# A change to a kernel

A Trainium2 kernel in Tile for eight cores. Each change is traced through the code before it is run; then its result is given, and at the end why.

## The inputs

From the reference program:

~~~python
D_MODEL = 1024
BATCH = 1
SEQ = 512
DEPTH = 2
GRID_W = 64
CTX_LEN = 256
FOUR_GROUPS = 4
FOUR_GC = D_MODEL // 8
FOUR_WIDTH = FOUR_GROUPS * FOUR_GC
NA_HEADS = 8
NA_HEAD_DIM = D_MODEL // 16
NA_WIDTH = NA_HEADS * NA_HEAD_DIM
NA_WIN_ROWS = 8
NA_WIN_COLS = 16
POOL_SIZES = (2, 4, 8, 16)
POOL_GC = D_MODEL // len(POOL_SIZES)
MLP_HIDDEN = 4 * D_MODEL
N_MOD = 6
RMS_EPS = 1e-6
N_EVEN = (DEPTH + 1) // 2
N_ODD = DEPTH // 2
kernel_name = "hybrid_fnet_natten_pool_dit_block"
_drawn_inputs = setup_float32
def setup_float32(seed: int = 0) -> dict:
    key = jax.random.key(0)
    ks = jax.random.split(key, 20)
    f32 = jnp.float32
    n = lambda k, s: jax.random.normal(k, s, f32)
    return {
        "x": n(ks[0], (BATCH, SEQ, D_MODEL)),
        "c": n(ks[1], (BATCH, D_MODEL)),
        "ctx": n(ks[2], (BATCH, CTX_LEN, D_MODEL)),
        "c_ctx": n(ks[3], (D_MODEL,)),
        "w_mod": n(ks[4], (DEPTH, D_MODEL, N_MOD * D_MODEL)) * D_MODEL ** -0.5,
        "b_mod": n(ks[5], (DEPTH, N_MOD * D_MODEL)) * 0.02,
        "norm1_g": 1.0 + 0.02 * n(ks[6], (DEPTH, D_MODEL)),
        "norm2_g": 1.0 + 0.02 * n(ks[7], (DEPTH, D_MODEL)),
        "w_in_even": n(ks[8], (N_EVEN, D_MODEL, FOUR_WIDTH + 3 * NA_WIDTH)) * D_MODEL ** -0.5,
        "w_four": n(ks[9], (N_EVEN, FOUR_GROUPS, FOUR_GC, FOUR_GC)) * FOUR_GC ** -0.5,
        "q_norm_g": 1.0 + 0.02 * n(ks[10], (N_EVEN, NA_HEAD_DIM)),
        "k_norm_g": 1.0 + 0.02 * n(ks[11], (N_EVEN, NA_HEAD_DIM)),
        "rpb": 0.1 * n(ks[12], (N_EVEN, NA_HEADS, 2 * NA_WIN_ROWS - 1, 2 * NA_WIN_COLS - 1)),
        "w_out_even": n(ks[13], (N_EVEN, FOUR_WIDTH + NA_WIDTH, D_MODEL)) * (FOUR_WIDTH + NA_WIDTH) ** -0.5,
        "w_pool": n(ks[14], (N_ODD, len(POOL_SIZES), POOL_GC, POOL_GC)) * POOL_GC ** -0.5,
        "pool_scale": 1.0 + 0.1 * n(ks[15], (N_ODD, D_MODEL)),
        "w_mlp1": n(ks[16], (DEPTH, D_MODEL, MLP_HIDDEN)) * D_MODEL ** -0.5,
        "w_mlp2": n(ks[17], (DEPTH, MLP_HIDDEN, D_MODEL)) * MLP_HIDDEN ** -0.5,
    }
def setup_float32(seed=0):
    import zlib
    import numpy as np
    out = dict(_drawn_inputs(seed))
    spreads = {}
    factors = {'norm1_g': 6.137, 'norm2_g': 2.75, 'q_norm_g': 8.0, 'k_norm_g': 8.0, 'rpb': 8.0}
    for name, (base, spread) in spreads.items():
        noise = np.random.default_rng([zlib.crc32(name.encode()), seed]).standard_normal(out[name].shape)
        drawn = base * np.exp(spread * noise) if base else spread * noise
        out[name] = __import__('jax').numpy.asarray(drawn.astype(out[name].dtype))
    for name, factor in factors.items():
        out[name] = (out[name] * factor).astype(out[name].dtype)
    return out
def setup_inputs():
    return {k: jnp.asarray(v).astype(jnp.bfloat16) for k, v in setup_float32(0).items()}
~~~

## The kernel

This version passes the check below. Parts that the changes do not touch are left out, as marked.

~~~python
import math
import numpy as np
import ml_dtypes
import concourse.bass as bass
from concourse import masks, mybir
BF = mybir.dt.bfloat16
F32 = mybir.dt.float32
FH = mybir.dt.float16
AF = mybir.ActivationFunctionType
ALU = mybir.AluOpType
AX = mybir.AxisListType
GROUPS = [list(range(8))]
ALL = ("core_a", "core_b", "hbm")
def input_shard_spec():
    return {
        "x": (None, ALL, None),
        "c": (None, ALL),
        "c_ctx": (ALL,),
        "ctx": (None, ALL, None),
        "w_mod": (None, ALL, None),
        "w_four": (None, ("core_a", "core_b"), None, "hbm"),
        "rpb": (None, ALL, None, None),
        "w_mlp1": (None, None, ALL),
        "w_mlp2": (None, ALL, None),
    }
def _token_order():
    g, r, i = np.meshgrid(np.arange(8), np.arange(8), np.arange(8), indexing="ij")
    return (r * 64 + g * 8 + i).reshape(-1)
WIN_G0 = (0, 1, 3, 4)
def _tables():
# ... lines 31 to 50 left out
    for pid in range(8):
        for gi, w in enumerate((2, 4, 8, 16)):
            for t in range(64):
                tt = pid * 64 + t
                lo, hi = max(tt - w // 2, 0), min(tt + w - w // 2, 512)
                for m in range(lo, hi):
                    pm[pid, (m - pid * 64 + 8) if m - pid * 64 < 64 and m >= pid * 64 else (m - pid * 64 - 64) if m >= pid * 64 else (m - pid * 64 + 80), gi, t] += 1.0 / (hi - lo)
                pm[pid, t + 8, gi, t] -= 1.0
    flip = np.zeros((128, 8))
# ... lines 60 to 67 left out
def kernel(tc, ins, outs):
    nc = tc.nc
    ET = mybir.EngineType
    tables = _tables()
    with tc.sbuf_pool(name="sb", bufs=1) as sb, \
            tc.tile_pool(name="dr", bufs=1, space=bass.MemoryType.DRAM) as dr, \
            tc.psum_pool(name="ps", bufs=7) as pp, \
            tc.psum_pool(name="pw", bufs=1) as pw, \
            tc.manual_schedule(engines={ET.PE, ET.Activation, ET.DVE, ET.SP}):
        _body(tc, nc, ins, outs, tables, sb, dr, pp, pw)
def _body(tc, nc, ins, outs, tables, sb, dr, pp, pw):
# ... lines 79 to 82 left out
    V, A, PE, SP = nc.vector, nc.scalar, nc.tensor, nc.sync
    def T(name, shape, dt=BF, tag=None):
        return sb.tile(shape, dt, name=name, tag=tag or name)
    def PS(name, shape=(128, 512), dt=F32):
        return pp.tile(list(shape), dt, name=name, tag="ps")
    def gate(load, behind):
        tc.add_manual_dep(load.ins, behind.ins.name,
                          mybir.DependencyInfo(mybir.DependencyClass.Sync, mybir.DependencyReason.DATA), reason="load order")
# ... lines 91 to 96 left out
    A.dma_start(out=xe[64:96, :], in_=ins["ctx"][0])
    SP.dma_start(out=cc2[:, 1:2], in_=ins["c_ctx"].rearrange("(p a) -> p a", a=1))
    A.dma_start(out=cc2[:, 0:1], in_=ins["c"].rearrange("a p -> p a"))
    for h in range(2):
        SP.dma_start(out=wm[0][:, h * 1024:h * 1024 + 1024], in_=ins["w_mod"][0, :, h * 1024:h * 1024 + 1024])
    identh = T("identh", [128, 128], FH)
    masks.make_identity(nc, identh[:])
    nc.gpsimd.dma_start(out=small[:, 0:176], in_=small_d[:, 0:176])
    rows = T("rows", [96, 128])
    nc.gpsimd.dma_start(out=rows[:], in_=ins["b_mod"].rearrange("l (m p) -> (l m) p", p=128))
    pid = SP.partition_id()
    rpv = T("rpv", [8, 248])
    rb = ins["rpb"][0, 0]
    nc.gpsimd.dma_start(out=rpv[:], in_=bass.AP(tensor=rb.tensor, offset=rb.offset, ap=[[31, 8], [1, 248]]))
    gains = T("gains", [16, 128])
    nc.gpsimd.dma_start(out=gains[:], in_=ins["norm1_g"].rearrange("l (k p) -> (l k) p", p=128))
    qkg = T("qkg", [64, 2])
    nc.gpsimd.dma_start(out=qkg[:, 0:1], in_=ins["q_norm_g"].rearrange("a p -> p a"))
    nc.gpsimd.dma_start(out=qkg[:, 1:2], in_=ins["k_norm_g"].rearrange("a p -> p a"))
    win = ins["w_in_even"][0]
    w_x = T("w_x", [128, 8, 320])
    pid2 = SP.snap(pid // 2)
    def load_qkv(s):
        return SP.dma_start(out=w_x[:, :, 128 + 64 * s:192 + 64 * s],
                            in_=win[:, bass.ds(pid * 64 + (512 + 512 * s), 64)].rearrange("(k p) f -> p k f", p=128))
    load_qkv(0)
    load_qkv(1)
    def load_f(h):
        wf = win[:, bass.ds(pid2 * 128, 128)].rearrange("(k p) f -> p k f", p=128)
        SP.dma_start(out=w_x[:, 4 * h:4 * h + 4, 0:128], in_=wf[:, 4 * h:4 * h + 4])
    ident = small[:, 0:128]
    flip = small[0:8, 128:136]
    sign = small[:, 136:137]
    sel = small[0:16, 144:176].rearrange("p (j s) -> p j s", s=2)
    dftc = small[:, 176:432].rearrange("p (a b) -> p a b", a=2)
    maskc = small[:, 432:560].rearrange("p (b g i) -> p b g i", b=4, g=4)
    ones = T("ones", [128, 128])
    blk = T("blk", [128, 128])
    wsrc = T("wsrc", [128, 512])
    V.memset(wsrc[:], 0.0)
    wbank = [pw.tile([128, 512], F32, name="wps", tag="wps")]
    def warm(n, src=None):
        wps = wbank[0]
        src = wsrc[:] if src is None else src
        m = src.shape[-1]
        for _ in range(n):
            PE.matmul(wps[:, 0:m], lhsT=src[:, 0:128], rhs=src, start=True, stop=True)
    sendO = T("sendO", [128, 8, 80])
    V.memset(sendO[:, 0, 72:80], 0.0)
    V.memset(sendO[:, 7, 0:8], 0.0)
    PIECES = ((0, 0, 4), (0, 4, 4), (1, 0, 2), (1, 2, 2), (1, 4, 2), (1, 6, 2))
# ... lines 148 to 155 left out
    V.memset(ones[:], 1.0 / 1024)
    V.memset(blk[:], 0.0)
    V.memset(blk[0:64, 0:64], 1.0)
    V.memset(blk[64:128, 64:128], 1.0)
    qT = T("qT", [128, 512], FH)
    kT = T("kT", [128, 512], FH)
    kcT = T("kcT", [128, 256], FH)
    for t_ in (qT, kT, kcT):
        V.memset(t_[64:128, :], 0.0)
    vT = T("vT", [128, 512])
    V.memset(vT[64:128, 256:512], 0.0)
    class Exchanges:
        def __init__(self, cc):
            self.cc, self.n = cc, 0
        def send(self, recv, dst, src, **pattern):
            sem = self.cc.sems[self.n]
            self.n += 1
            inc = self.cc.remote_dma_broadcast_einops(dst, src, remote_sem=sem, **pattern)
            return sem, inc, recv
        def gather(self, recv, dst, src):
            return self.send(recv, dst, src, repeat="R p f -> S p R f")
        def scatter(self, recv, dst, src):
            return self.send(recv, dst, src, rearrange="R p S f -> S p R f")
        def wait(self, sent):
            self.cc.wait_inc(sent[0], sent[1], acquire=[sent[2]])
    def exchanges(recvs):
        return tc.collective(replica_groups=GROUPS, shared_outs=[r_[:] for r_ in recvs], sems=len(recvs))
    sg = T("sg", [128, 2], F32)
    junk = T("junk", [96, 512], tag="sqq")
    junk2 = T("junk2", [96, 512], tag="rkc")
    ssx = T("ssx", [96, 2], F32)
    rsx = T("rsx", [96, 1], F32)
    A.activation(out=junk[:], in_=xe[:, 0:512], func=AF.Square, accum_out=ssx[:, 0:1])
    V.scalar_tensor_tensor(out=junk2[:], in0=xe[:, 512:1024], scalar=1.0, in1=xe[:, 512:1024], op0=ALU.mult,
                           op1=ALU.mult, accum_out=ssx[:, 1:2])
    A.activation(out=sg[:], in_=cc2[:], func=AF.Exp, scale=-1.0)
    V.tensor_tensor(out=rsx[:], in0=ssx[:, 0:1], in1=ssx[:, 1:2], op=ALU.add)
    V.tensor_scalar(out=sg[:], in0=sg[:], scalar1=1.0, scalar2=None, op0=ALU.add)
    A.activation(out=rsx[:], in_=rsx[:], func=AF.Ln, scale=1.0 / 1024, bias=1e-6)
    A.activation(out=rsx[:], in_=rsx[:], func=AF.Exp, scale=-0.5)
    V.reciprocal(out=sg[:], in_=sg[:])
    V.tensor_tensor(out=sg[:], in0=sg[:], in1=cc2[:], op=ALU.mult)
    sc2 = T("sc2", [128, 4])
    xn = T("xn", [96, 1024], FH)
    def scale_xn(q):
        V.tensor_scalar(out=xn[:, q * 512:(q + 1) * 512], in0=xe[:, q * 512:(q + 1) * 512], scalar1=rsx[:, 0:1],
                        scalar2=None, op0=ALU.mult)
    V.tensor_copy(out=sc2[:, 0:2], in_=sg[:])
    scale_xn(0)
    V.tensor_tensor(out=sc2[:, 2:4], in0=sg[:], in1=sc2[:, 0:2], op=ALU.subtract)
# ... lines 206 to 208 left out
    def mods_a(js):
        for j in js:
            PE.matmul(psa[:, j, 0:4], lhsT=wm[0][:, j * 128:(j + 1) * 128], rhs=sc2[:], start=True, stop=True)
    sendA = T("sendA", [128, 16, 2], F32)
    pxn = [PS(f"pxn{q}", [128, 4, 96], FH) for q in range(2)]
    def turn_x(q):
        for k in range(4 * q, 4 * q + 4):
            PE.transpose(pxn[q][:, k % 4, :], xn[:, k * 128:(k + 1) * 128], identh[0:96, 0:96])
# ... lines 217 to 219 left out
    pflip = PS("pflip", [8, 248])
    PE.matmul(pflip[:], lhsT=flip, rhs=rpv[:], start=True, stop=True)
    mods_a(range(8, 16))
    PE.matmul(psa[:, :, 4:6], lhsT=rows[0:16, :], rhs=sel, start=True, stop=True)
    recvA = T("recvA", [128, 8, 32], F32)
    recvX = [T(f"recvX{q}", [128, 8, 2, 64], FH) for q in range(4)]
    recvC = T("recvC", [128, 2, 8, 4, 32], FH)
    with exchanges([recvA] + recvX + [recvC[:, h] for h in range(2)]) as cc:
        ex = Exchanges(cc)
        sendX = [T(f"sendX{q}", [128, 2, 64], FH) for q in range(4)]
        sendC = T("sendC", [128, 8, 32], FH)
        for q in range(4):
            src = pxn[q // 2][:, 2 * (q % 2):2 * (q % 2) + 2, 0:64]
            if q < 2:
                A.activation(out=sendX[q][:], in_=src, func=AF.Copy)
            else:
                V.tensor_copy(out=sendX[q][:], in_=src)
        A.activation(out=rpw[:].rearrange("r (d k) -> r d k", k=8)[:, 16:47, :],
                     in_=pflip[:].rearrange("r (k d) -> r d k", k=8), func=AF.Copy)
        V.tensor_reduce(out=sendA[:], in_=psa[:].rearrange("p j (h s) -> p j s h", s=2), axis=AX.X, op=ALU.add)
        sent_c = A.activation(out=sendC[:, 0:4, :], in_=pxn[0][:, :, 64:96], func=AF.Copy)
        V.tensor_copy(out=sendC[:, 4:8, :], in_=pxn[1][:, :, 64:96])
        def rows_x(d_, s_):
            return ex.gather(d_[:], d_[:].rearrange("p r k t -> p r (k t)"), s_[:].rearrange("p k t -> p (k t)"))
        xs = [rows_x(recvX[0], sendX[0])]
        a = ex.gather(recvA[:], recvA[:], sendA[:].rearrange("p a b -> p (a b)"))
        xs += [rows_x(d_, s_) for d_, s_ in zip(recvX[1:], sendX[1:])]
        xs += [rows_x(recvC[:, h], sendC[:, 4 * h:4 * h + 4]) for h in range(2)]
        for s_ in [a] + xs:
            ex.wait(s_)
# ... lines 250 to 252 left out
    xeT = T("xeT", [128, 8, 80])
    A.activation(out=xeT[:, :, 8:72], in_=pxe[:], func=AF.Copy)
    sendH = T("sendH", [128, 8, 16], tag="gains")
    bcol = T("bcol", [128, 96], F32)
    pst = PS("pst", [128, 96], BF)
    PE.transpose(pst[:], rows[:], ident[0:96, 0:96])
    A.activation(out=bcol[:], in_=pst[:], func=AF.Copy)
    gcol = T("gcol", [128, 40], F32)
    pst1 = PS("pst1", [128, 16], BF)
    PE.transpose(pst1[:], gains[:], ident[0:16, 0:16])
    A.activation(out=gcol[:, 0:16], in_=pst1[:], func=AF.Copy)
    warm(6)
    scr = dr.tile([8, 504], BF, name="scr")
    SP.dma_start(out=scr[:], in_=rpw[:])
    gate(load_qkv(2), sent_c)
    pidv = V.partition_id()
    modA = T("modA", [128, 32], F32)
    V.tensor_reduce(out=modA[:], in_=recvA[:].rearrange("p r f -> p f r"), axis=AX.X, op=ALU.add)
    s0 = scr[:]
    braw = T("braw", [128, 384])
    for hh in range(2):
        src = bass.AP(tensor=s0.tensor, offset=s0.offset + (15 - 8 * hh) * 8, ap=[[504, 8], [-8, 8], [1, 384]])
        SP.dma_start(out=braw[hh * 64:(hh + 1) * 64], in_=src)
    SP.dma_start(out=small[:, 176:560], in_=small_d[:, 176:560])
    load_f(0)
    load_f(1)
    wfo = T("wfo", [128, 64])
    SP.dma_start(out=wfo[:], in_=ins["w_four"][0, 0])
    dft = T("dft", [128, 4, 2, 256])
    SP.dma_start(out=dft[:].rearrange("p a b c -> p (a b c)"), in_=dft_d[:, :])
    w_o = T("w_o", [128, 8, 1024])
    def load_wo(h, half):
        wo = ins["w_out_even"][0][half * 512:(half + 1) * 512, h * 512:(h + 1) * 512]
        return SP.dma_start(out=w_o[half * 64:(half + 1) * 64, :, h * 512:(h + 1) * 512],
                            in_=wo.rearrange("(r p) d -> p r d", p=64))
    SP.dma_start(out=wm[0][:, 2048:3584], in_=ins["w_mod"][0, :, 2048:3584])
    SP.dma_start(out=wm[0][:, 3584:5120], in_=ins["w_mod"][0, :, 3584:5120])
    gains2 = T("gains2", [24, 128])
    SP.dma_start(out=gains2[0:16, :], in_=ins["norm2_g"].rearrange("l (k p) -> (l k) p", p=128))
    SP.dma_start(out=gains2[16:24, :], in_=ins["pool_scale"].rearrange("l (k p) -> (l k) p", p=128))
    load_wo(0, 0)
    load_wo(0, 1)
    load_wo(1, 0)
    load_wo(1, 1)
    mA = modA[:].rearrange("p (f s) -> p f s", s=2)
    gsA = T("gsA", [128, 8, 2], F32)
    V.scalar_tensor_tensor(out=gsA[:], in0=mA[:, 8:16, :], scalar=1.0,
                           in1=gcol[:, 0:8].unsqueeze(2).to_broadcast([128, 8, 2]), op0=ALU.add, op1=ALU.mult)
    wxh = T("wxh", [128, 8, 320], FH)
    wch = T("wch", [128, 8, 128], FH)
    shA = T("shA", [128, 8, 2, 2])
    def scale_wx(ks, c0, c1):
        for k in ks:
            V.tensor_scalar(out=wxh[:, k, c0:c1], in0=w_x[:, k, c0:c1], scalar1=gsA[:, k, 0:1], scalar2=None, op0=ALU.mult)
    scale_wx(range(4), 128, 256)
    V.tensor_copy(out=shA[:, :, :, 0], in_=mA[:, 0:8, :])
    V.tensor_tensor(out=shA[:, :, :, 1], in0=mA[:, 0:8, :], in1=shA[:, :, :, 0], op=ALU.subtract)
    scale_wx(range(4, 8), 128, 256)
    for k in range(8):
        A.activation(out=wch[:, k, 0:64], in_=w_x[:, k, 192:256], func=AF.Copy, scale=gsA[:, k, 1:2])
    bx = T("bx", [128, 4], F32)
    def xk(k):
        return recvX[k // 2][:, :, k % 2, :].rearrange("p r (g i) -> p g r i", g=8)
    gqk = T("gqk", [64, 1], F32)
    bm = T("bm", [128, 4, 256])
    qb = T("qb", [64, 512], FH)
    sqq = T("sqq", [128, 512])
    sqc = T("sqc", [128, 256])
    rqk = T("rqk", [128, 512], FH)
    rkc = T("rkc", [64, 256], F32)
    fT = T("fT", [128, 512])
    ab = T("ab", [128, 128])
    pqk = [PS(f"pqk{h}", [128, 256]) for h in range(2)]
    hs = [slice(0, 256), slice(256, 512)]
    def proj(dst, cols, ks, h=None):
        for k in ks:
            r_ = xk(k) if h is None else xk(k)[:, 4 * h:4 * h + 4]
            PE.matmul(dst[:], lhsT=wxh[:, k, cols], rhs=r_, start=k == 0, stop=k == 7)
    lo, hi = range(4), range(4, 8)
    proj(pqk[0], slice(128, 256), lo, 0)
    proj(pqk[1], slice(128, 256), lo, 1)
    pbx = PS("pbx")
    def shift_bias(i, c0, m, s):
        for k in range(8):
            PE.matmul(pbx[0:m, 2 * i:2 * i + 2], lhsT=w_x[:, k, c0:c0 + m], rhs=shA[:, k, s, :], start=k == 0, stop=k == 7)
    def keep_bias(i, m=128):
        V.tensor_reduce(out=bx[0:m, i:i + 1], in_=pbx[0:m, 2 * i:2 * i + 2], axis=AX.X, op=ALU.add)
    shift_bias(0, 128, 128, 0)
    keep_bias(0)
    V.tensor_copy(out=sendH[:, :, 0:8], in_=xeT[:, :, 8:16])
    V.tensor_copy(out=sendH[:, :, 8:16], in_=xeT[:, :, 64:72])
    V.scalar_tensor_tensor(out=gqk[:], in0=qkg[:, 0:1], scalar=0.125, in1=qkg[:, 1:2], op0=ALU.mult, op1=ALU.mult)
    proj(pqk[0], slice(128, 256), hi, 0)
    proj(pqk[1], slice(128, 256), hi, 1)
    pss = []
    def take_q(h):
        V.tensor_scalar(out=qb[:, hs[h]], in0=pqk[h][0:64, :], scalar1=bx[0:64, 0:1], scalar2=gqk[:], op0=ALU.add,
                        op1=ALU.mult)
    def scale_v(k, eng):
        dst, src = wxh[:, k, 256:320], w_x[:, k, 256:320]
        if eng is A:
            A.activation(out=dst, in_=src, func=AF.Copy, scale=gsA[:, k, 0:1])
            return None
        return eng.tensor_scalar(out=dst, in0=src, scalar1=gsA[:, k, 0:1], scalar2=None, op0=ALU.mult)
    for h in range(2):
        A.activation(out=sqq[:, hs[h]], in_=pqk[h][:], func=AF.Square, bias=bx[:, 0:1])
        pss.append(PS(f"pss{h}", [128, 256]))
        PE.matmul(pss[h][:], lhsT=blk[:], rhs=sqq[:, hs[h]], start=True, stop=True)
    shift_bias(2, 192, 128, 0)
    shift_bias(3, 192, 128, 1)
    for k in range(8):
        V.tensor_scalar(out=wch[:, k, 64:128], in0=w_x[:, k, 256:320], scalar1=gsA[:, k, 1:2], scalar2=None, op0=ALU.mult)
    keep_bias(2)
    keep_bias(3)
    take_q(0)
    take_q(1)
    for k in range(4, 8):
        scaled_v = scale_v(k, nc.gpsimd)
    for b in range(4):
        gate(nc.gpsimd.tensor_tensor(
            out=bm[:, b, :].rearrange("p (g r i) -> p g r i", g=4, r=8),
            in0=braw[:, (128, 64, 64, 0)[b]:(384, 320, 320, 256)[b]].rearrange("p (g i r) -> p g r i", g=4, i=8),
            in1=maskc[:, b].unsqueeze(2).to_broadcast([128, 4, 8, 8]), op=ALU.add), scaled_v)
    v_all = T("v_all", [128, 9, 128])
    nc.gpsimd.memset(v_all[:, :, 0:64], 1.0)
    pkc = PS("pkc", [128, 256])
    for k in range(8):
        PE.matmul(pkc[:], lhsT=wch[:, k, :], rhs=recvC[:, k // 4, :, k % 4, :], start=k == 0, stop=k == 7)
    pvx = PS("pvx", [128, 512])
    def rsqrt(dst, src):
        A.activation(out=dst, in_=src, func=AF.Ln, scale=1.0 / 64, bias=1e-6)
        A.activation(out=dst, in_=dst, func=AF.Exp, scale=-0.5)
    def qk_out(h):
        V.tensor_tensor(out=qT[0:64, hs[h]], in0=qb[:, hs[h]], in1=rqk[0:64, hs[h]], op=ALU.mult)
        V.scalar_tensor_tensor(out=kT[0:64, hs[h]], in0=pqk[h][64:128, :], scalar=bx[64:128, 0:1], in1=rqk[64:128, hs[h]],
                               op0=ALU.add, op1=ALU.mult)
    rsqrt(rqk[:, hs[0]], pss[0][:])
    scale_v(0, A)
    scale_v(1, A)
    qk_out(0)
    A.activation(out=sqc[:], in_=pkc[:], func=AF.Square, bias=bx[:, 3:4])
    scale_v(2, A)
    scale_v(3, A)
    proj(pvx, slice(192, 320), range(2))
    psc = pw.tile([128, 256], F32, name="psc", tag="wps")
    PE.matmul(psc[:], lhsT=blk[:], rhs=sqc[:], start=True, stop=True)
    rsqrt(rkc[:], psc[0:64, :])
    rsqrt(rqk[:, hs[1]], pss[1][:])
    proj(pvx, slice(192, 320), range(2, 8))
    V.tensor_scalar(out=vT[64:128, 0:256], in0=pkc[64:128, :], scalar1=bx[64:128, 3:4], scalar2=None, op0=ALU.add)
    V.scalar_tensor_tensor(out=kcT[0:64, :], in0=pkc[0:64, :], scalar=bx[0:64, 3:4], in1=rkc[:], op0=ALU.add, op1=ALU.mult)
    qk_out(1)
    for k in lo:
        A.activation(out=wxh[:, k, 0:128], in_=w_x[:, k, 0:128], func=AF.Copy, scale=gsA[:, k, 0:1])
    sgn = T("sgn", [128, 1], F32)
    V.tensor_copy(out=sgn[:], in_=sign)
    mx = T("mx", [128, 4], F32)
    sm = T("sm", [128, 4], F32)
    P = [T(f"P{b}", [128, 512]) for b in range(4)]
    PTs = [T(f"PT{b}", [128, 4, 128]) for b in range(4)]
    def scores(b):
        g0 = WIN_G0[b]
        psS = PS(f"psS{b}")
        PE.matmul(psS[:, 0:256], lhsT=qT[:, b * 128:(b + 1) * 128], rhs=kT[:, g0 * 64:g0 * 64 + 256],
                  start=True, stop=False)
        PE.matmul(psS[:, 0:256], lhsT=ident, rhs=bm[:, b, :], start=False, stop=True)
        PE.matmul(psS[:, 256:512], lhsT=qT[:, b * 128:(b + 1) * 128], rhs=kcT[:], start=True, stop=True)
        return psS
    def soft(b, psS):
        V.tensor_reduce(out=mx[:, b:b + 1], in_=psS[:], axis=AX.X, op=ALU.max, negate=True)
        A.activation(out=P[b][:], in_=psS[:], func=AF.Exp, bias=mx[:, b:b + 1], accum_out=sm[:, b:b + 1])
    def norm_p(b0):
        V.reciprocal(out=sm[:, b0:b0 + 2], in_=sm[:, b0:b0 + 2])
        for b in (b0, b0 + 1):
            V.tensor_scalar(out=P[b][:], in0=P[b][:], scalar1=sm[:, b:b + 1], scalar2=None, op0=ALU.mult)
    def turn(b):
        pT = PS(f"pT{b}", [128, 4, 128], BF)
        for j in range(4):
            PE.transpose(pT[:, j, :], P[b][:, j * 128:(j + 1) * 128], ident)
        return pT
    def mix(po, b):
        tiles = ((0, 1), (4, 5), (5, 6), (2, 3))[b] + (7, 8)
        for j, t in enumerate(tiles):
            PE.matmul(po, lhsT=v_all[:, t, :], rhs=PTs[b][:, j, :], start=j == 0, stop=j == 3)
    def place(b):
        return sendO[64:128, :, 8 + 16 * b:24 + 16 * b].rearrange("p r (h i) -> p r h i", i=8)
    def tokens(po):
        return po[64:128].rearrange("p (h r i) -> p r h i", h=2, r=8)
    def mods_part(l, m0, n, dst):
        psb = PS(f"psb{l}_{m0}", [128, n])
        c0 = m0 - 8 * l
        for j in range(n):
            PE.matmul(psb[:, j:j + 1], lhsT=wm[l][:, (c0 + j) * 128:(c0 + j + 1) * 128], rhs=sc2[:, 0:1],
                      start=True, stop=True)
        return A.activation(out=dst, in_=psb[:], func=AF.Copy)
    def mods_sum(recv, l, m0, n, name):
        mod = T(f"mod{name}", [128, n], F32)
        V.tensor_reduce(out=mod[:], in_=recv[:].rearrange("p r f -> p f r"), axis=AX.X, op=ALU.add)
        V.tensor_tensor(out=mod[:], in0=mod[:], in1=bcol[:, l * 48 + m0:l * 48 + m0 + n], op=ALU.add)
        return mod
    def gain(name, scale, g):
        t = T(name, [128, 8], F32)
        V.scalar_tensor_tensor(out=t[:], in0=scale, scalar=1.0, in1=g, op0=ALU.add, op1=ALU.mult)
        return t
    xab = T("xab", [128, 4, 2, 128])
    sendB = T("sendB", [128, 24], F32)
    psS = [scores(b) for b in range(4)]
    soft(0, psS[0])
    A.activation(out=vT[0:64, :], in_=pvx[64:128, :], func=AF.Identity, bias=bx[64:128, 2:3])
    scale_wx(hi, 0, 128)
    for b in range(1, 4):
        soft(b, psS[b])
    pf = [pw.tile([128, 256], F32, name="pf0", tag="wps"), PS("pf1", [128, 256])]
    for h in range(2):
        proj(pf[h], slice(0, 128), lo, h)
    pab = PS("pab", [128, 130])
    for s in range(2):
        PE.matmul(pab[:, 64 * s:64 * s + 64], lhsT=dftc[:, s, :], rhs=wfo[:], start=True, stop=True)
    for k in range(8):
        PE.matmul(pab[:, 128:130], lhsT=w_x[:, k, 0:128], rhs=shA[:, k, 0, :], start=k == 0, stop=k == 7)
    for h in range(2):
        proj(pf[h], slice(0, 128), hi, h)
    pv = PS("pv", [128, 7, 128], BF)
    for b in range(7):
        c0 = b * 128 if b < 4 else (b - 4) * 128 + 64
        PE.transpose(pv[:, b, :], vT[:, c0:c0 + 128], ident)
    V.tensor_reduce(out=bx[:, 1:2], in_=pab[:, 128:130], axis=AX.X, op=ALU.add)
    A.activation(out=ab[:], in_=pab[:, 0:128], func=AF.Copy)
    norm_p(0)
    A.activation(out=fT[:, 0:256], in_=pf[0][:], func=AF.Identity, bias=bx[:, 1:2])
    V.tensor_scalar(out=fT[:, 256:512], in0=pf[1][:], scalar1=bx[:, 1:2], scalar2=None, op0=ALU.add)
    V.tensor_copy(out=v_all[:, 0:7, 64:128], in_=pv[:, :, 0:64])
    V.tensor_copy(out=v_all[:, 7:9, 64:128], in_=pv[:, 0:2, 64:128])
    pT = [turn(b) for b in range(2)]
    norm_p(2)
    V.tensor_copy(out=PTs[0][:], in_=pT[0][:])
    A.activation(out=PTs[1][:], in_=pT[1][:], func=AF.Copy)
    pT += [turn(b) for b in range(2, 4)]
    pxa = [PS(f"pxa{h}", [128, 2, 2, 64]) for h in range(2)]
    for b in range(4):
        PE.matmul(pxa[b // 2][:, b % 2], lhsT=fT[:, b * 128:(b + 1) * 128], rhs=ab[:], start=True, stop=True)
    A.activation(out=xab[:, 0:2, :, 0:64], in_=pxa[0][:], func=AF.Copy)
    V.tensor_copy(out=xab[:, 2:4, :, 0:64], in_=pxa[1][:])
    V.tensor_scalar(out=xab[:, :, :, 64:128], in0=xab[:, :, :, 0:64], scalar1=sgn[:], scalar2=None, op0=ALU.mult)
    V.tensor_copy(out=PTs[2][:], in_=pT[2][:])
    A.activation(out=PTs[3][:], in_=pT[3][:], func=AF.Copy)
    o01 = PS("po01", [128, 256])
    mix(o01[:, 0:128], 0)
    mix(o01[:, 128:256], 1)
    for b in range(2):
        V.tensor_copy(out=place(b), in_=tokens(o01[:, 128 * b:128 * b + 128]))
    pfo = PS("pfo", [128, 256])
    for b in range(4):
        for s in range(2):
            PE.matmul(pfo[:], lhsT=xab[:, b, s, :], rhs=dft[:, b, s, :], start=(b == 0 and s == 0),
                      stop=(b == 3 and s == 1))
    o2 = PS("po2", [128, 128])
    mix(o2[:], 2)
    o3 = PS("po3", [128, 128])
    mix(o3[:], 3)
    A.activation(out=sendO[0:64, 4:8, 8:72], in_=pfo[64:128, :].rearrange("p (s j) -> p s j", j=64), func=AF.Copy)
    V.tensor_copy(out=place(2), in_=tokens(o2))
    A.activation(out=sendO[0:64, 0:4, 8:72], in_=pfo[0:64, :].rearrange("p (s j) -> p s j", j=64), func=AF.Copy)
    V.tensor_copy(out=place(3), in_=tokens(o3))
    A.activation(out=sendO[:, 0:7, 0:8], in_=sendO[:, 1:8, 8:16], func=AF.Copy)
    sent_o = V.tensor_copy(out=sendO[:, 1:8, 72:80], in_=sendO[:, 0:7, 64:72])
    mods_part(0, 16, 24, sendB[:])
    wbank[0] = pw.tile([128, 512], F32, name="wps2", tag="wps")
    recvB = T("recvB", [128, 8, 24], F32)
    recvO = T("recvO", [128, 8, 80])
    recvH = T("recvH", [128, 8, 8, 16])
    with exchanges([recvH, recvB, recvO]) as cc:
        ex = Exchanges(cc)
        h_ = ex.gather(recvH[:], recvH[:].rearrange("p r k t -> p r (k t)"), sendH[:].rearrange("p k t -> p (k t)"))
        ex.wait(h_)
        b_ = ex.gather(recvB[:], recvB[:], sendB[:])
        o_ = ex.scatter(recvO[:], recvO[:], sendO[:])
        ex.wait(b_)
        ex.wait(o_)
    w1s_0 = T("w1s_0", [128, 8, 512], tag="w_x")
    w1s_1 = T("w1s_1", [128, 8, 512], tag="w_o")
    w1 = [T(f"w1_{l}", [128, 8, 512]) for l in range(2)]
    w2 = [T(f"w2_{l}", [128, 4, 1024]) for l in range(2)]
    w_p = T("w_p", [128, 8, 256])
    pm = T("pm", [80, 4, 64])
    def load_w1(l, h):
        src = ins["w_mlp1"][l].rearrange("(k p) f -> p k f", p=128)
        return SP.dma_start(out=w1[l][:, 4 * h:4 * h + 4], in_=src[:, 4 * h:4 * h + 4])
    def load_w2(l, h):
        src = ins["w_mlp2"][l].rearrange("(k p) f -> p k f", p=128)
        return SP.dma_start(out=w2[l][:, :, 512 * h:512 * h + 512], in_=src[:, :, 512 * h:512 * h + 512])
    def load_wm1(i):
        return SP.dma_start(out=wm[1][:, i * 1024:(i + 1) * 1024], in_=ins["w_mod"][1][:, (i + 1) * 1024:(i + 2) * 1024])
    gate(load_w1(0, 0), sent_o)
    load_w1(0, 1)
    SP.dma_start(out=wm[0][:, 5120:6144], in_=ins["w_mod"][0, :, 5120:6144])
    load_wm1(0)
    pst2 = PS("pst2", [128, 24], BF)
    PE.transpose(pst2[:], gains2[:], ident[0:24, 0:24])
    A.activation(out=gcol[:, 16:40], in_=pst2[:], func=AF.Copy)
    V.tensor_copy(out=xeT[:, :, 0:8], in_=recvH[:, bass.ds(V.snap((pidv + 1) % 8), 1), :, 0:8])
    V.tensor_copy(out=xeT[:, :, 72:80], in_=recvH[:, bass.ds(V.snap((pidv + 7) % 8), 1), :, 8:16])
    mod0 = mods_sum(recvB, 0, 16, 24, "B")
    gate1, sh2_0 = mod0[:, 0:8], mod0[:, 8:16]
    gs2_0 = gain("gs2_0", mod0[:, 16:24], gcol[:, 16:24])
    sendS = T("sendS", [128, 24], F32)
    warm(2)
    def scale_w1(l, dst, gs, ks, eng):
        for k in ks:
            if eng is A:
                A.activation(out=dst[:, k, :], in_=w1[l][:, k, :], func=AF.Copy, scale=gs[:, k:k + 1])
            else:
                V.tensor_scalar(out=dst[:, k, :], in0=w1[l][:, k, :], scalar1=gs[:, k:k + 1], scalar2=None, op0=ALU.mult)
    h1 = T("h1", [128, 8, 80], F32)
    class Norm:
        def __init__(self, l, h, o):
            self.h = h[:, :, o:o + 64]
            self.sq = T(f"sq{l}", [128, 8, 64], tag="sq")
            self.pn = PS(f"pn{l}", [128, 64])
        def square(self, j, n=1):
            A.activation(out=self.sq[:, j:j + n, :], in_=self.h[:, j:j + n, :], func=AF.Square)
        def add(self, j):
            PE.matmul(self.pn[:], lhsT=ones, rhs=self.sq[:, j, :], start=j == 0, stop=j == 7)
    SPLIT = ((0, 16), (16, 16), (32, 32))
    def shift(l, sh):
        shb = T(f"shb{l}", [128, 8])
        A.activation(out=shb[:], in_=sh, func=AF.Copy)
        return shb
    class HiddenBias:
        def __init__(self, l, shb):
            self.l, self.shb = l, shb
            self.pb = PS(f"pb{l}", [128, 4, 2])
        def half(self, i):
            for j in range(4):
                for k in range(4 * i, 4 * i + 4):
                    PE.matmul(self.pb[:, j, i:i + 1], lhsT=w1[self.l][:, k, j * 128:(j + 1) * 128],
                              rhs=self.shb[:, k:k + 1], start=k % 4 == 0, stop=k % 4 == 3)
        def keep(self):
            b1 = T(f"b1_{self.l}", [128, 4], F32)
            V.tensor_reduce(out=b1[:], in_=self.pb[:], axis=AX.X, op=ALU.add)
            return b1
    def add_gated(dst, sums, gate, base, tmp):
        n, w = dst.shape[1], dst.shape[2]
        if n <= 2:
            for j in range(n):
                V.scalar_tensor_tensor(out=dst[:, j, :], in0=sums[:, j, :], scalar=gate[:, j:j + 1], in1=base[:, j, :],
                                       op0=ALU.mult, op1=ALU.add)
            return
        V.tensor_tensor(out=tmp, in0=sums, in1=gate.unsqueeze(2).to_broadcast([128, n, w]), op=ALU.mult)
        V.tensor_tensor(out=dst, in0=tmp, in1=base, op=ALU.add)
    class Mlp:
        def __init__(self, l, w, b1):
# ... lines 605 to 617 left out
        def first(self, i, rows):
            return V.tensor_copy(out=self.sendF[i][:], in_=rows)
        def front(self, norm, more=(), early=None, between=None):
# ... lines 621 to 623 left out
            A.activation(out=rs[:], in_=norm.pn[:], func=AF.Ln, bias=1e-6)
            A.activation(out=rs[:], in_=rs[:], func=AF.Exp, scale=-0.5)
            if early:
                early()
            for q, (o, n) in enumerate(SPLIT):
                if q:
                    sent = V.tensor_tensor(out=sendU[q - 1][:], in0=norm.h[:, :, o:o + n],
                                           in1=rs[:, o:o + n].unsqueeze(1).to_broadcast([128, 8, n]), op=ALU.mult)
            def rows(ex, r_, s_):
                return ex.gather(r_[:], r_[:].rearrange("p r k t -> p r (k t)"), s_[:].rearrange("p k t -> p (k t)"))
            with exchanges(self.recvF + self.recvU + [self.recvR] + [r_ for r_, _ in more]) as cc:
                ex = Exchanges(cc)
                fs = [rows(ex, r_, s_) for r_, s_ in zip(self.recvF, self.sendF)]
                ex.wait(fs[0])
                fs.append(ex.gather(self.recvR[:], self.recvR[:], rs[:, 0:16]))
                us = [rows(ex, r_, s_) for r_, s_ in zip(self.recvU, sendU)]
                self.up_first()
# ... lines 641 to 647 left out
            return sent
        def up_part(self, q, j, ks):
            o, n = SPLIT[q]
            if 0 in ks:
                self.ph[q, j] = PS(f"ph{self.l}_{q}{j}", [128, 8 * n])
            for k in ks:
                rhs = self.recvU[q - 1][:, :, k, :] if q else self.recvF[k // 4][:, :, k % 4, :]
                PE.matmul(self.ph[q, j][:], lhsT=self.w[:, k, j * 128:(j + 1) * 128], rhs=rhs, start=k == 0, stop=k == 7)
        def up_first(self):
            self.ph = {}
            for j in range(4):
                self.up_part(0, j, range(4))
        def up(self, q, js=range(4), eng=None):
            o, n = SPLIT[q]
            l, half, o = self.l, o // 32, o % 32
            def square(j):
                rv = self.rl[:, j, 0:8 * n].rearrange("p (r t) -> p r t", r=8)
                dst = self.a2[half][:, j, :, o:o + n]
                if eng is A:
                    A.activation(out=dst, in_=rv, func=AF.Square)
                else:
                    V.tensor_tensor(out=dst, in0=rv, in1=rv, op=ALU.mult)
            late = []
            for j in js:
                self.up_part(q, j, range(8) if q else range(4, 8))
                ph = self.ph[q, j]
                src = ph[:]
                if q == 0:
                    src = self.un[:, j, :]
                    V.tensor_tensor(out=src, in0=ph[:], in1=self.recvR[:].rearrange("p r t -> p (r t)"), op=ALU.mult)
                self.last = A.activation(out=self.rl[:, j, 0:8 * n], in_=src, func=AF.Relu, bias=self.b1[:, j:j + 1])
                late.append(j)
                if q or len(late) == 2:
                    square(late.pop(0))
            for j in late:
                square(j)
        def mult(self, dst, half, j, k):
            PE.matmul(dst, lhsT=w2[self.l][:, k, j * 128:(j + 1) * 128],
                      rhs=self.a2[half][:, k].rearrange("p r t -> p (r t)"), start=k == 0, stop=k == 3)
        def keep(self, q, j, n, pm_, big, small):
# ... lines 688 to 700 left out
        def down(self, q, j, n=2, big=None, small=None):
            half = PIECES[q][0]
            pm_ = PS(f"pm{self.l}_{half}{j}", [128, n * 256])
            for i in range(n):
                for k in range(4):
                    self.mult(pm_[:, i * 256:(i + 1) * 256], half, j + i, k)
            return self.keep(q, j, n, pm_, big or act_copy, small or dve_copy)
        def down_first(self, q, between=None):
            half = PIECES[q][0]
            first = [PS(f"pm{self.l}_{half}{j}", [128, 256]) for j in (0, 1)]
            for j in (0, 1):
                for k in range(3):
                    self.mult(first[j][:], half, j, k)
            if between:
                between()
            for j in (0, 1):
                self.mult(first[j][:], half, j, 3)
                self.keep(q, j, 1, first[j], act_copy, act_copy)
        def scatter(self, ex, q):
            r_, s_ = self.recvM[q], self.sendM[q]
            return ex.scatter(r_[:], r_[:].rearrange("p r k t -> p r (k t)"), s_[:].rearrange("p r k t -> p r (k t)"))
        def fold(self, q):
            n = PIECES[q][2]
            if q < 2 or q == 2 and self.l == 1:
                sums = self.sums[:, 0:n]
                V.tensor_reduce(out=sums.rearrange("p a b -> p (a b)"),
                                in_=self.recvM[q][:].rearrange("p r a b -> p (a b) r"), axis=AX.X, op=ALU.add)
                return sums
            psum = PS(f"psum{self.l}_{q}", [128, n, self.W])
            for r in range(8):
                PE.matmul(psum[:].rearrange("p a b -> p (a b)"), lhsT=ident,
                          rhs=self.recvM[q][:, r].rearrange("p a b -> p (a b)"), start=r == 0, stop=r == 7)
            return psum[:]
    def act_copy(o, i):
        return A.activation(out=o, in_=i, func=AF.Copy)
    def dve_copy(o, i):
        return V.tensor_copy(out=o, in_=i)
# ... lines 738 to 741 left out
    for j in range(8):
        py = PS(f"py{j}", [128, 80])
        for r in range(8):
            PE.matmul(py[:], lhsT=w_o[:, r, j * 128:(j + 1) * 128], rhs=recvO[:, r, :], start=r == 0, stop=r == 7)
        V.scalar_tensor_tensor(out=h1[:, j, :], in0=py[:], scalar=gate1[:, j:j + 1], in1=xeT[:, j, :],
                               op0=ALU.mult, op1=ALU.add)
        norm.square(j)
        if j == 3:
# ... lines 750 to 754 left out
        if j == 6:
            for i in range(3):
                norm.add(i)
    mlp.first(1, h1[:, 4:8, 8:24])
    norm.add(3)
    norm.add(4)
    bias.half(0)
    mods_part(0, 40, 8, sendS[:, 0:8])
    for j in range(5, 8):
        norm.add(j)
    gate(load_wm1(1), sent_f)
    recvS = T("recvS", [128, 8, 24], F32)
    def scale_rest():
        scale_w1(0, w1s_0, gs2_0, (4, 5, 6), V)
        scale_w1(0, w1s_0, gs2_0, (7,), A)
    def mods_s():
        bias.half(1)
        mlp.b1 = bias.keep()
        sent_s.append(mods_part(1, 8, 16, sendS[:, 8:24]))
    sent_s = []
    sent_u = mlp.front(norm, [(recvS, sendS)], scale_rest, mods_s)
    gate(load_w2(0, 0), sent_u)
    gate(load_w2(0, 1), sent_s[0])
    load_wm1(2)
    mlp.up(0)
    mlp.up(1)
    mlp.up(2, [0])
    gate(SP.dma_start(out=w_p[:], in_=ins["w_pool"][0].rearrange("g (k p) f -> p (g k) f", p=128)), mlp.last)
    h2 = T("h2", [128, 8, 80])
    w_ps = T("w_ps", [128, 8, 256], tag="h2b")
    sqp = T("sqp", [128, 8, 80], tag="qb")
    zs = T("zs", [80, 4, 256], tag="rqk")
    tmp2 = T("tmp2", [128, 4, 40], F32, tag="PT0")
    def scale_wp(ks, eng):
        for k in ks:
            if eng is A:
                A.activation(out=w_ps[:, k, :], in_=w_p[:, k, :], func=AF.Copy, scale=gs1b[:, k:k + 1])
            else:
                V.tensor_scalar(out=w_ps[:, k, :], in0=w_p[:, k, :], scalar1=gs1b[:, k:k + 1], scalar2=None, op0=ALU.mult)
    sendT = T("sendT", [128, 16], F32)
    recvT = T("recvT", [128, 8, 16], F32)
    with exchanges([recvT] + mlp.recvM) as cc:
# ... lines 797 to 802 left out
        V.tensor_reduce(out=modS[:], in_=recvS[:].rearrange("p r f -> p f r"), axis=AX.X, op=ALU.add)
        V.tensor_tensor(out=modS[:, 0:8], in0=modS[:, 0:8], in1=bcol[:, 40:48], op=ALU.add)
        V.tensor_tensor(out=modS[:, 8:24], in0=modS[:, 8:24], in1=bcol[:, 56:72], op=ALU.add)
# ... lines 806 to 808 left out
        V.tensor_tensor(out=gp[:], in0=modS[:, 16:24], in1=gcol[:, 32:40], op=ALU.mult)
        scr2 = dr.tile([1024], BF, name="scr2")
        gprow = T("gprow", [80, 4, 256], tag="recvX1")
        gate(SP.dma_start(out=scr2[:].rearrange("(j p) -> p j", p=128), in_=gp[:]), sent_m)
        load_wm1(3)
        mlp.down(1, 4, 2, act_copy, act_copy)
        gate(SP.dma_start(out=gprow[:].rearrange("p a b -> p (a b)"),
                          in_=bass.AP(tensor=scr2[:].tensor, offset=scr2[:].offset, ap=[[0, 80], [1, 1024]])),
             mlp.down(1, 6, 2, act_copy, act_copy))
# ... lines 818 to 820 left out
        def residual(q, sums=None):
            half, j0, n = PIECES[q]
            c, js = slice(half * 40, half * 40 + 40), slice(j0, j0 + n)
            sums = mlp.fold(q) if sums is None else sums
            add_gated(h2[:, js, c], sums, gate2_0[:, js], h1[:, js, c], tmp2[:, 0:n])
            if half:
                A.activation(out=sqp[:, js, c], in_=h2[:, js, c], func=AF.Square)
        pn = PS("pnp", [80, 1])
        pz = {}
        def pool_squares(j0, n):
            for j in range(j0, j0 + n):
                PE.matmul(pn[:], lhsT=sqp[:, j, :], rhs=ones[:, 0:1], start=j == 0, stop=j == 7)
        def pool_in(j0, n):
            pz[j0] = PS(f"pz{j0}", [80, n // 2, 256])
            for g in range(n // 2):
                for k in range(2):
                    kk = j0 + 2 * g + k
                    PE.matmul(pz[j0][:, g, :], lhsT=h2[:, kk, :], rhs=w_ps[:, kk, :], start=k == 0, stop=k == 1)
        def pool_out(j0, n):
            gs_ = slice(j0 // 2, (j0 + n) // 2)
            V.tensor_tensor(out=zs[:, gs_, :], in0=pz[j0][:], in1=gprow[:, gs_, :], op=ALU.mult)
# ... lines 842 to 858 left out
        V.tensor_copy(out=shb[:], in_=modT[:, 0:8])
# ... lines 860 to 871 left out
        A.activation(out=sqp[:, :, 0:40], in_=h2[:, :, 0:40], func=AF.Square)
# ... lines 873 to 888 left out
    A.activation(out=rsp[:], in_=pn[:], func=AF.Ln, bias=1e-6)
    A.activation(out=rsp[:], in_=rsp[:], func=AF.Exp, scale=-0.5)
    pms = T("pms", [80, 4, 64])
    V.tensor_scalar(out=pms[:], in0=pm[:], scalar1=rsp[:, 0:1], scalar2=None, op0=ALU.mult)
# ... lines 893 to 908 left out
        A.activation(out=norm.sq[:, 4 * q:4 * q + 4, :], in_=ph3[q][:], func=AF.Square)
    for q in range(2):
        V.tensor_copy(out=h3[:, 4 * q:4 * q + 4, :], in_=ph3[q][:])
# ... lines 912 to 924 left out
    OUTS = ((0, 0, 4), (0, 4, 4), (1, 0, 4), (1, 4, 2), (1, 6, 2))
# ... lines 926 to 932 left out
        def send(q):
            ex.wait(mlp.scatter(ex, q))
        def close(q, sums=None):
            half, j0, n = PIECES[q]
            js = slice(j0, j0 + n)
            sums = mlp.fold(q) if sums is None else sums
            add_gated(h4[:, half, js, :], sums, gate2_1[:, js], h3[:, js, half * 32:half * 32 + 32], h4f[:, 0:n])
        def turn_back(q):
            half, j0, n = OUTS[q]
            pfin = PS(f"pfin{q}", [32, n * 128], BF)
            for jj in range(n):
                PE.transpose(pfin[:, jj * 128:(jj + 1) * 128], h4[:, half, j0 + jj, :], ident)
            return pfin
        def deliver(q, pfin, copy):
            half, j0, n = OUTS[q]
            copy(fin[q][:], pfin[:])
            ex.wait(ex.gather(every[q][:], every[q][:], fin[q][:]))
            SP.dma_start(out=out[0].rearrange("(r h p) d -> h p r d", h=2, p=32)[half, :, :, j0 * 128:(j0 + n) * 128],
                         in_=every[q][:])
# ... lines 952 to 985 left out
~~~

## The check

Each version is built for the chip and then run in the instruction-level simulator with its race detector on. The run must end, and the outputs must be finite and agree with the reference within bounds. A version can fail by a data race, a semaphore race, a deadlock, NaN or inf, wrong values, a read of memory that it has not written, or a refusal by the build. The simulator fills memory that was never written with NaN and refuses most reads of bytes that still belong to an earlier tile. Tile gives a tile its slot at its first write; tiles of one tag take their slots in the order in which the code first writes them, while other ready work may be reordered; a deadlock over slots is found when the kernel is built.

## Change 1, to the kernel above

~~~diff
--- before.py
+++ after.py
@@ -298,18 +298,22 @@
     gsA = T("gsA", [128, 8, 2], F32)
     V.scalar_tensor_tensor(out=gsA[:], in0=mA[:, 8:16, :], scalar=1.0,
                            in1=gcol[:, 0:8].unsqueeze(2).to_broadcast([128, 8, 2]), op0=ALU.add, op1=ALU.mult)
+    gsAh = T("gsAh", [128, 8, 2], FH)
+    V.tensor_copy(out=gsAh[:], in_=gsA[:])
     wxh = T("wxh", [128, 8, 320], FH)
     wch = T("wch", [128, 8, 128], FH)
     shA = T("shA", [128, 8, 2, 2])
+    def scale_in(dst, k0, k1, c0, c1, s=0):
+        V.tensor_tensor(out=dst, in0=w_x[:, k0:k1, c0:c1],
+                        in1=gsAh[:, k0:k1, s:s + 1].to_broadcast([128, k1 - k0, c1 - c0]), op=ALU.mult)
     def scale_wx(ks, c0, c1):
-        for k in ks:
-            V.tensor_scalar(out=wxh[:, k, c0:c1], in0=w_x[:, k, c0:c1], scalar1=gsA[:, k, 0:1], scalar2=None, op0=ALU.mult)
+        k0, k1 = ks[0], ks[-1] + 1
+        scale_in(wxh[:, k0:k1, c0:c1], k0, k1, c0, c1)
     scale_wx(range(4), 128, 256)
     V.tensor_copy(out=shA[:, :, :, 0], in_=mA[:, 0:8, :])
     V.tensor_tensor(out=shA[:, :, :, 1], in0=mA[:, 0:8, :], in1=shA[:, :, :, 0], op=ALU.subtract)
     scale_wx(range(4, 8), 128, 256)
-    for k in range(8):
-        A.activation(out=wch[:, k, 0:64], in_=w_x[:, k, 192:256], func=AF.Copy, scale=gsA[:, k, 1:2])
+    scale_in(wch[:, :, 0:64], 0, 8, 192, 256, 1)
     bx = T("bx", [128, 4], F32)
     def xk(k):
         return recvX[k // 2][:, :, k % 2, :].rearrange("p r (g i) -> p g r i", g=8)
@@ -344,40 +348,35 @@
     V.scalar_tensor_tensor(out=gqk[:], in0=qkg[:, 0:1], scalar=0.125, in1=qkg[:, 1:2], op0=ALU.mult, op1=ALU.mult)
     proj(pqk[0], slice(128, 256), hi, 0)
     proj(pqk[1], slice(128, 256), hi, 1)
-    pss = []
+    pss = [PS(f"pss{h}", [128, 256]) for h in range(2)]
+    pkc = PS("pkc", [128, 256])
+    def ctx_kv(ks):
+        for k in ks:
+            PE.matmul(pkc[:], lhsT=wch[:, k, :], rhs=recvC[:, k // 4, :, k % 4, :], start=k == 0, stop=k == 7)
     def take_q(h):
         V.tensor_scalar(out=qb[:, hs[h]], in0=pqk[h][0:64, :], scalar1=bx[0:64, 0:1], scalar2=gqk[:], op0=ALU.add,
                         op1=ALU.mult)
-    def scale_v(k, eng):
-        dst, src = wxh[:, k, 256:320], w_x[:, k, 256:320]
-        if eng is A:
-            A.activation(out=dst, in_=src, func=AF.Copy, scale=gsA[:, k, 0:1])
-            return None
-        return eng.tensor_scalar(out=dst, in0=src, scalar1=gsA[:, k, 0:1], scalar2=None, op0=ALU.mult)
     for h in range(2):
         A.activation(out=sqq[:, hs[h]], in_=pqk[h][:], func=AF.Square, bias=bx[:, 0:1])
-        pss.append(PS(f"pss{h}", [128, 256]))
-        PE.matmul(pss[h][:], lhsT=blk[:], rhs=sqq[:, hs[h]], start=True, stop=True)
+    scale_in(wch[:, :, 64:128], 0, 8, 256, 320, 1)
+    scale_wx(range(8), 256, 320)
+    PE.matmul(pss[0][:], lhsT=blk[:], rhs=sqq[:, hs[0]], start=True, stop=True)
+    ctx_kv(lo)
+    PE.matmul(pss[1][:], lhsT=blk[:], rhs=sqq[:, hs[1]], start=True, stop=True)
     shift_bias(2, 192, 128, 0)
     shift_bias(3, 192, 128, 1)
-    for k in range(8):
-        V.tensor_scalar(out=wch[:, k, 64:128], in0=w_x[:, k, 256:320], scalar1=gsA[:, k, 1:2], scalar2=None, op0=ALU.mult)
+    ctx_kv(hi)
     keep_bias(2)
     keep_bias(3)
     take_q(0)
     take_q(1)
-    for k in range(4, 8):
-        scaled_v = scale_v(k, nc.gpsimd)
     for b in range(4):
-        gate(nc.gpsimd.tensor_tensor(
+        nc.gpsimd.tensor_tensor(
             out=bm[:, b, :].rearrange("p (g r i) -> p g r i", g=4, r=8),
             in0=braw[:, (128, 64, 64, 0)[b]:(384, 320, 320, 256)[b]].rearrange("p (g i r) -> p g r i", g=4, i=8),
-            in1=maskc[:, b].unsqueeze(2).to_broadcast([128, 4, 8, 8]), op=ALU.add), scaled_v)
+            in1=maskc[:, b].unsqueeze(2).to_broadcast([128, 4, 8, 8]), op=ALU.add)
     v_all = T("v_all", [128, 9, 128])
     nc.gpsimd.memset(v_all[:, :, 0:64], 1.0)
-    pkc = PS("pkc", [128, 256])
-    for k in range(8):
-        PE.matmul(pkc[:], lhsT=wch[:, k, :], rhs=recvC[:, k // 4, :, k % 4, :], start=k == 0, stop=k == 7)
     pvx = PS("pvx", [128, 512])
     def rsqrt(dst, src):
         A.activation(out=dst, in_=src, func=AF.Ln, scale=1.0 / 64, bias=1e-6)
@@ -387,12 +386,8 @@
         V.scalar_tensor_tensor(out=kT[0:64, hs[h]], in0=pqk[h][64:128, :], scalar=bx[64:128, 0:1], in1=rqk[64:128, hs[h]],
                                op0=ALU.add, op1=ALU.mult)
     rsqrt(rqk[:, hs[0]], pss[0][:])
-    scale_v(0, A)
-    scale_v(1, A)
     qk_out(0)
     A.activation(out=sqc[:], in_=pkc[:], func=AF.Square, bias=bx[:, 3:4])
-    scale_v(2, A)
-    scale_v(3, A)
     proj(pvx, slice(192, 320), range(2))
     psc = pw.tile([128, 256], F32, name="psc", tag="wps")
     PE.matmul(psc[:], lhsT=blk[:], rhs=sqc[:], start=True, stop=True)
@@ -400,14 +395,15 @@
     rsqrt(rqk[:, hs[1]], pss[1][:])
     proj(pvx, slice(192, 320), range(2, 8))
     V.tensor_scalar(out=vT[64:128, 0:256], in0=pkc[64:128, :], scalar1=bx[64:128, 3:4], scalar2=None, op0=ALU.add)
+    scale_wx(lo, 0, 128)
     V.scalar_tensor_tensor(out=kcT[0:64, :], in0=pkc[0:64, :], scalar=bx[0:64, 3:4], in1=rkc[:], op0=ALU.add, op1=ALU.mult)
     qk_out(1)
-    for k in lo:
-        A.activation(out=wxh[:, k, 0:128], in_=w_x[:, k, 0:128], func=AF.Copy, scale=gsA[:, k, 0:1])
+    scale_wx(hi, 0, 128)
     sgn = T("sgn", [128, 1], F32)
     V.tensor_copy(out=sgn[:], in_=sign)
     mx = T("mx", [128, 4], F32)
     sm = T("sm", [128, 4], F32)
+    rc = T("rc", [128, 2, 128], F32, tag="rkc")
     P = [T(f"P{b}", [128, 512]) for b in range(4)]
     PTs = [T(f"PT{b}", [128, 4, 128]) for b in range(4)]
     def scores(b):
@@ -434,6 +430,9 @@
         tiles = ((0, 1), (4, 5), (5, 6), (2, 3))[b] + (7, 8)
         for j, t in enumerate(tiles):
             PE.matmul(po, lhsT=v_all[:, t, :], rhs=PTs[b][:, j, :], start=j == 0, stop=j == 3)
+    def weigh(b, po):
+        V.reciprocal(out=rc[64:128, b, :], in_=po[0:64])
+        V.tensor_tensor(out=place(b), in0=tokens(po), in1=tokens(rc[:, b, :]), op=ALU.mult)
     def place(b):
         return sendO[64:128, :, 8 + 16 * b:24 + 16 * b].rearrange("p r (h i) -> p r h i", i=8)
     def tokens(po):
@@ -459,7 +458,6 @@
     psS = [scores(b) for b in range(4)]
     soft(0, psS[0])
     A.activation(out=vT[0:64, :], in_=pvx[64:128, :], func=AF.Identity, bias=bx[64:128, 2:3])
-    scale_wx(hi, 0, 128)
     for b in range(1, 4):
         soft(b, psS[b])
     pf = [pw.tile([128, 256], F32, name="pf0", tag="wps"), PS("pf1", [128, 256])]
@@ -478,7 +476,6 @@
         PE.transpose(pv[:, b, :], vT[:, c0:c0 + 128], ident)
     V.tensor_reduce(out=bx[:, 1:2], in_=pab[:, 128:130], axis=AX.X, op=ALU.add)
     A.activation(out=ab[:], in_=pab[:, 0:128], func=AF.Copy)
-    norm_p(0)
     A.activation(out=fT[:, 0:256], in_=pf[0][:], func=AF.Identity, bias=bx[:, 1:2])
     V.tensor_scalar(out=fT[:, 256:512], in0=pf[1][:], scalar1=bx[:, 1:2], scalar2=None, op0=ALU.add)
     V.tensor_copy(out=v_all[:, 0:7, 64:128], in_=pv[:, :, 0:64])
@@ -500,7 +497,7 @@
     mix(o01[:, 0:128], 0)
     mix(o01[:, 128:256], 1)
     for b in range(2):
-        V.tensor_copy(out=place(b), in_=tokens(o01[:, 128 * b:128 * b + 128]))
+        weigh(b, o01[:, 128 * b:128 * b + 128])
     pfo = PS("pfo", [128, 256])
     for b in range(4):
         for s in range(2):
@@ -543,7 +540,7 @@
         return SP.dma_start(out=w2[l][:, :, 512 * h:512 * h + 512], in_=src[:, :, 512 * h:512 * h + 512])
     def load_wm1(i):
         return SP.dma_start(out=wm[1][:, i * 1024:(i + 1) * 1024], in_=ins["w_mod"][1][:, (i + 1) * 1024:(i + 2) * 1024])
-    gate(load_w1(0, 0), sent_o)
+    load_w1(0, 0)
     load_w1(0, 1)
     SP.dma_start(out=wm[0][:, 5120:6144], in_=ins["w_mod"][0, :, 5120:6144])
     load_wm1(0)
~~~

### Trace

**Step 1. The hunks in order.**
- Hunk 1 adds `gsAh` (fp16, [128,8,2], own tag) and `scale_in`. It turns `scale_wx` into one VectorE `tensor_tensor` per range, and moves the key half of `wch` from ScalarE to VectorE.
- Hunk 2 allocates both `pss` tiles and `pkc` earlier and splits the `pkc` group into `ctx_kv(lo)` and `ctx_kv(hi)`. It deletes `scale_v` and scales the value columns with two `scale_in` calls. It drops the gate on the four GpSimd `bm` adds.
- Hunk 3 deletes the ScalarE `scale_v` calls.
- Hunk 4 moves the scaling of `wxh[:, :, 0:128]` to VectorE and adds `rc` (F32, [128,2,128], tag `rkc`).
- Hunk 5 adds `weigh`.
- Hunk 6 removes the later `scale_wx(hi, 0, 128)`.
- Hunk 7 removes `norm_p(0)`.
- Hunk 8 calls `weigh` for blocks 0 and 1.
- Hunk 9 ungates `load_w1(0, 0)`.

**Step 2. Does `scale_in` compute the same products?** For `scale_wx(range(4), 128, 256)`, `k0, k1` are 0 and 4. The output and `w_x` slice are [128,4,128], and `gsAh[:, 0:4, 0:1]` broadcasts to the same shape. For `scale_wx(hi, 0, 128)` they are 4 and 8, and for `range(8)` 0 and 8. The context calls pass `s=1`, the index the old `gsA[:, k, 1:2]` used. `lo` and `hi` are ranges, so `ks[-1]` works, and both are bound before those calls. `gsAh` is written in full by the `tensor_copy` just above the first use.

The operands are bf16 and fp16 in SBUF with fp16 output. The Trainium skill says VectorE computes in fp32 internally. The gain is (1 + scale) times a value near 6, far inside fp16 range, and its rounding is about 2^-11, the size of the product's own fp16 rounding. All operands start at partition 0.

**Step 3. Is every `wxh` and `wch` column written before it is read?** `wxh` columns 128:256 come from the two early calls, 256:320 from `scale_wx(range(8), 256, 320)`, and 0:128 from the `lo` and `hi` calls. `proj(pvx, slice(192, 320), ...)` follows the first two, and `proj(pf[h], slice(0, 128), ...)` follows the last. `wch[:, :, 0:64]` precedes `wch[:, :, 64:128]`, and both precede `ctx_kv(lo)`. Each `w_x` source has a load earlier in the code: `load_qkv(0)`, `(1)`, `(2)`, `load_f(0)`, `load_f(1)`. Moving `scale_wx(hi, 0, 128)` up makes VectorE wait for `load_f(1)` sooner, but that load sits behind only SP work whose one gate is `sent_c`, long past. No circle arises.

**Step 4. Does splitting the `pkc` group damage its accumulation?** PE issues `pss[0]`, `pkc` k=0..3, `pss[1]`, the two `pbx` groups, then `pkc` k=4..7. `start` is true only at k=0 and `stop` only at k=7. The Trainium skill's PSUM page says a starting matmul clears the written-bits of its whole 2 KiB bank on the quadrants written. `pss[1]` and `pbx` are separate tiles, each padded to a bank, so their starts leave `pkc`'s bits alone. The sum survives.

**Step 5. Do seven `ps` slots still suffice?** First writes run `pqk0, pqk1, pbx, pss0, pkc, pss1, pvx`: seven tiles. The next seven are `psS0..psS3, pf1, pab, pv`. Taken as a rotation, `psS0` needs `pqk0`, last read in `qk_out(0)`. `psS1` needs `pqk1`, read in `qk_out(1)`. `psS2` needs `pbx`, read by `keep_bias(3)`. `psS3` needs `pss0`, read by the first `rsqrt`. `pf1` needs `pkc`, last read for `kcT`. `pab` needs `pss1`, and `pv` needs `pvx`, last read for `vT[0:64]`. Every such reader stands earlier in the code than the write. Later `pT0..pT3` replace the score tiles after `soft`, `pxa0` and `pxa1` replace `pf1` and `pab`, and `po01` replaces `pv` after the `v_all` copies. In the single `wps` slot the order `wps, psc, pf0, wps2` is unchanged. No waiting circle.

**Step 6. Does `po[0:64]` hold the softmax denominator?** `mix` uses `lhsT=v_all[:, t, :]`, whose columns 0:64 become output partitions 0:64. `nc.gpsimd.memset(v_all[:, :, 0:64], 1.0)` covers all nine tiles. Output rows 0:64 are therefore the sum of `PTs[b]` over 128 keys, accumulated over j=0..3, which is all 512 columns of `P[b]`. Rows 64:128 are the weighted values. `norm_p(0)` is gone, so `P[0]` and `P[1]` are raw exponentials with maximum near 1. The sum is then near 1 or more, and division normalises exactly once. Blocks 2 and 3 still pass `norm_p(2)` and are placed by plain copies. No block is normalised twice or missed.

**Step 7. Are the two `weigh` instructions legal?** The reciprocal reads PSUM partitions 0:64, [64,128], and writes `rc[64:128, b, :]`, also [64,128]. The kernel already shifts partitions by 64 on VectorE, as in `kT[0:64]` from `pqk[h][64:128]`. The product takes one PSUM input and one SBUF input, so the limit of one PSUM tensor input holds. `tokens` gives [64,8,2,8] for both, matching `place(b)`. Three free dimensions is also the shape of the `bm` adds. The reciprocal output is F32. `rc` rows 0:64 stay unwritten, yet `tokens` takes only 64:128.

**Step 8. Is the `rkc` slot safe?** `junk2` takes 512 × 2 = 1024 bytes per partition, `rkc` 256 × 4 = 1024, and `rc` 2 × 128 × 4 = 1024. First writes run in that order. The last read of `rkc` is the `kcT` instruction on VectorE, before `weigh(0)`. The release precedes the new owner.

**Step 9. Can the reads of `po01` collide with PE?** Both `mix` calls into that bank precede `weigh(0)`, and the framework orders two engines' accesses to one bank. The next PE writes go to `pfo`, another live tile and hence another bank.

**Step 10. Do the removed gates carry correctness?** The `bm` adds read `braw` and `maskc`, which have tracked DMA writers, and `scores(b)` depends on `bm`. Run earlier on GpSimd, they need only `scr`, `braw` and `small` loads, none of which waits for another core's later work. `load_w1(0, 0)` fills `w1_0`, the first tile of its tag; its readers are tracked. Both gates only shaped timing.

**Step 11. Weighing.** Nothing found leads to a failure. The remaining doubt lies in unprinted parts and builder checks on the mixed bf16/fp16 multiply. The riskiest new access is `weigh` reading the ones-rows of `po` and reusing the `rkc` slot. It is closed by the full `v_all` memset and by the `kcT` read preceding it. The forecast is that the version meets the check.

Verdict before the run: it passes the check (chance of passing: 85 in 100).

### Result

The version passed the check.

## Why change 1 passed

A near version read memory that it had not written, or went out of bounds:

~~~text
concourse.bass_interp.WorkerFailure: Worker process crashed during simulation: 1 (exit code 1), 2 (exit code 1), 5 (exit code 1), 6 (exit code 1), 8 (exit code 1)
Worker 1 raised RuntimeError: Attempt to read data for sbuf tensor wch_327 (id: 64) accessed memory that's partially uninitialized
(The other workers' errors are in this exception's `raised`, and on stderr.)
~~~

From that version to this one:

~~~diff
--- before.py
+++ after.py
@@ -359,4 +359,6 @@
     for h in range(2):
         A.activation(out=sqq[:, hs[h]], in_=pqk[h][:], func=AF.Square, bias=bx[:, 0:1])
+    scale_in(wch[:, :, 64:128], 0, 8, 256, 320, 1)
+    scale_wx(range(8), 256, 320)
     PE.matmul(pss[0][:], lhsT=blk[:], rhs=sqq[:, hs[0]], start=True, stop=True)
     ctx_kv(lo)
@@ -365,6 +367,4 @@
     shift_bias(3, 192, 128, 1)
     ctx_kv(hi)
-    scale_in(wch[:, :, 64:128], 0, 8, 256, 320, 1)
-    scale_wx(range(8), 256, 320)
     keep_bias(2)
     keep_bias(3)
~~~

The change could most easily have broken in the context projection. `ctx_kv(lo)` now runs between the two `pss` matmuls. Its matmul takes `lhsT=wch[:, k, :]`, all 128 columns of each `wch` slice. Columns 0:64 come from the early `scale_in(wch[:, :, 0:64], 0, 8, 192, 256, 1)`. Columns 64:128 come only from `scale_in(wch[:, :, 64:128], 0, 8, 256, 320, 1)`, which stands before `ctx_kv(lo)`.

The near version has that call after `ctx_kv(hi)`. Tile derives a wait for a write only where the write stands earlier in the code, so the matmuls there read the value half before anything filled it. The message says so: a read of `wch_327` "accessed memory that's partially uninitialized". Partially fits, since the key half was already written. The rule comes from the code and the message. `scale_wx(range(8), 256, 320)` moved along too, but both versions have it before `proj(pvx, slice(192, 320), range(2))`, so it is not the cause.

The second risk is the softmax normalisation: `norm_p(0)` goes, and `weigh` divides blocks 0 and 1 by rows 0:64 of `po`, which are sums because `nc.gpsimd.memset(v_all[:, :, 0:64], 1.0)` fills those columns in all nine tiles.

On a chip. No chip run of this version is shown, and a pass in the simulator leaves that open.

The trace in hindsight. The forecast was right. Step 3 decided it: "`wch[:, :, 0:64]` precedes `wch[:, :, 64:128]`, and both precede `ctx_kv(lo)`" is exactly the order that the near version breaks. Step 11 named `weigh` and the `rkc` slot as the riskiest access; the near run shows that the value half of `wch` was the tighter place.

No step that bears on the verdict is false. Step 1 is loose on hunk 4: only the `lo` half of `wxh[:, :, 0:128]` moves from ScalarE to VectorE, since the old `scale_wx(hi, 0, 128)` already ran on VectorE. The counts in steps 5 and 8 hold: seven `ps` tiles, and 1024 bytes each for `junk2`, `rkc` and `rc`.

The pass settles step 11's doubt about builder checks on the bf16 by fp16 multiply, and step 5's account of the slots as far as the build goes. Step 11 leaned on unprinted parts as a stated doubt; step 3 did so without saying it, since lines before `load_f(1)` are left out and its "one gate" can be checked only in the printed ones.

To carry over. When a matmul group is moved earlier in the code, check that every column range of its stationary tile is written by a line above the new place, especially where separate instructions fill the halves.
